# A change to a kernel

A Trainium2 kernel in Tile for eight cores. Each change is traced through the code before it is run; then its result is given, and at the end why.

## The inputs

From the reference program:

~~~python
D_MODEL = 1024
BATCH = 1
SEQ = 512
DEPTH = 1
CHUNK = 64
MIX_WIDTH = D_MODEL
ATTN_WIDTH = MIX_WIDTH // 2
ATTN_HEAD_DIM = 64
ATTN_HEADS = ATTN_WIDTH // ATTN_HEAD_DIM
ATTN_KV_HEADS = max(1, ATTN_HEADS // 4)
ATTN_GROUP = ATTN_HEADS // ATTN_KV_HEADS
WINDOW = 128
WIN_CHUNKS = WINDOW // CHUNK
DN_WIDTH = MIX_WIDTH - ATTN_WIDTH
DN_HEAD_DIM = 128
DN_HEADS = DN_WIDTH // DN_HEAD_DIM
DN_CONV_WIDTH = 4
N_EXPERTS = 32
TOP_K = 4
D_FF = D_MODEL
SWIGLU_LIMIT = 7.0
SWIGLU_ALPHA = 1.702
MOE_BLOCK = 128
NORM_EPS = 1e-6
IN_SIZES = (ATTN_HEADS * ATTN_HEAD_DIM, ATTN_KV_HEADS * ATTN_HEAD_DIM, ATTN_KV_HEADS * ATTN_HEAD_DIM,
            DN_WIDTH, DN_WIDTH, DN_WIDTH, DN_WIDTH, DN_HEADS, DN_HEADS)
IN_WIDTH = sum(IN_SIZES)
IN_SPLITS = tuple(int(s) for s in np.cumsum(IN_SIZES)[:-1])
kernel_name = "hybrid_swa_sink_gdn_moe_block"
~~~

The reference program's inputs, by name, type and shape, before any split over the cores:

~~~text
x: bfloat16 [1, 512, 1024]
norm_mix_w: bfloat16 [1, 1024]
w_in: bfloat16 [1, 1024, 2824]
attn_q_norm_w: bfloat16 [1, 64]
attn_k_norm_w: bfloat16 [1, 64]
attn_sinks: bfloat16 [1, 8]
dn_conv_w: bfloat16 [1, 4, 1536]
dn_a_log: bfloat16 [1, 4]
dn_dt_bias: bfloat16 [1, 4]
dn_out_norm_w: bfloat16 [1, 128]
w_out: bfloat16 [1, 1024, 1024]
norm_ffn_w: bfloat16 [1, 1024]
router_w: bfloat16 [1, 1024, 32]
router_b: bfloat16 [1, 32]
expert_w_gate_up: bfloat16 [1, 32, 1024, 2048]
expert_b_gate_up: bfloat16 [1, 32, 2048]
expert_w_down: bfloat16 [1, 32, 1024, 1024]
expert_b_down: bfloat16 [1, 32, 1024]
~~~

## The kernel

This version passes the check below. Parts that the changes do not touch are left out, as marked.

~~~python
from concourse import mybir, bass
BF = mybir.dt.bfloat16
F = mybir.dt.float32
I32 = mybir.dt.int32
A = mybir.AluOpType
AF = mybir.ActivationFunctionType
X = mybir.AxisListType.X
E8 = ("core_a", "core_b", "hbm")
RG = [list(range(8))]
EPS = 1e-6
C = 128
def input_shard_spec():
    return {
        "expert_w_gate_up": (None, E8, None, None),
        "expert_w_down": (None, E8, None, None),
        "expert_b_gate_up": (None, E8, None),
    }
class Arena:
    def __init__(self, pool, limit):
        self.pool, self.limit, self.held, self.names = pool, limit, [], {}
    def __call__(self, name, shape, dtype, s, e):
        if name in self.names:
            return self.pool.tile(shape, dtype, name=name, tag=name, offset=self.names[name])
        n = 1
        for d in shape[1:]:
            n *= d
        size = -(-n * mybir.dt.size(dtype) // 32) * 32
        self.place(name, size, s, e)
        return self.pool.tile(shape, dtype, name=name, tag=name, offset=self.names[name])
    def place(self, name, size, s, e):
        off = 0
        for o, z, s2, e2 in sorted(self.held):
            if s2 <= e and s <= e2 and o < off + size and off < o + z:
                off = o + z
        assert off + size <= self.limit, (name, off, size, [(q, sum(h[1] for h in self.held if h[2] <= q <= h[3])) for q in range(s, e + 1)])
        self.held.append((off, size, s, e))
        self.names[name] = off
def kernel(tc, ins, outs):
    nc = tc.nc
    V, S, G, T, P = nc.vector, nc.scalar, nc.gpsimd, nc.tensor, nc.sync
# ... lines 41 to 44 left out
    E = mybir.EngineType
    SYNC = mybir.DependencyInfo(mybir.DependencyClass.Sync, mybir.DependencyReason.DATA)
    def merge(gens, until=None):
        while gens:
            for g in list(gens):
                try:
                    next(g)
                except StopIteration:
                    gens.remove(g)
                    if g is until:
                        return
    with tc.sbuf_pool(name="sb", bufs=1) as pool, tc.psum_pool(name="pp", bufs=8) as pp:
        al = Arena(pool, 207 * 1024)
        def ps(dt=F):
            return pp.tile([128, 512] if dt == F else [128, 1024], dt, name="ps", tag="ps")
        spans = {"w00": (0, 60), "w01": (0, 60), "w10": (0, 60), "w11": (0, 52), "w20": (0, 52),
                 "w21": (30, 52), "w02": (30, 60), "w12": (30, 60), "w22": (30, 60)}
        for nm, (s0, e0) in spans.items():
            al.place(nm, 16384, s0, e0)
        for nm, kb, s0 in (
            [("acc", 8, 40), ("S1", 4, 40), ("Sg", 4, 40)]
            + [("y%d_" % e, 2, 40) for e in range(4)]
            + [("sgt%d" % e, 1, 40) for e in range(4)]
            + [("xe0", 2, 40), ("xe1", 2, 40), ("act0", 2, 50), ("act1", 2, 50), ("act2", 2, 50), ("act3", 2, 50), ("ga0", 2, 50), ("ga1", 2, 50), ("eex", 2, 50), ("up", 2, 50)]
        ):
            al.place(nm, kb * 1024, s0, 60)
        x = ins["x"]
        x_sb = al("x_sb", [128, 4, 1024], BF, 0, 10)
        W = al("W", [128, 8, 648], BF, 0, 10)
# ... lines 74 to 85 left out
        rb = al("rb", [64, 32], BF, 0, 39)
        bdn = al("bdn", [32, 1024], BF, 0, 45)
        bcol = al("bcol", [128, 8, 8], BF, 0, 39)
        xo = al("xo", [64, 1024], BF, 0, 39)
# ... lines 90 to 93 left out
        S.dma_start(out=wmix[:], in_=ins["norm_mix_w"][0].rearrange("(p k) -> p k", k=8))
        hd = ap_ // 2
        hf = ap_ % 2
        S.dma_start(out=cw[:, 0:128], in_=cwv[:, bass.ds(hd * 128 + 512, 128)])
        S.dma_start(out=cw[:, 128:256], in_=cwv[:, bass.ds(hd * 128, 128)])
        S.dma_start(out=cw[:, 256:320], in_=cwv[:, bass.ds(hd * 128 + hf * 64 + 1024, 64)])
        S.dma_start(out=cw[:, 320:384], in_=cwv[:, bass.ds(hd * 128 + (1 - hf) * 64 + 1024, 64)])
        hd = sp // 2
        hf = sp % 2
        for t in range(4):
            P.dma_start(out=x_sb[:, t, :], in_=x[0, 128 * t : 128 * (t + 1), :])
            if t == 3:
                P.dma_start(out=W[:, :, 264:392], in_=wv[:, :, bass.ds(hd * 128 + 1280, 128)])
        P.dma_start(out=W[:, :, 392:520], in_=wv[:, :, bass.ds(hd * 128 + 768, 128)])
        P.dma_start(out=W[:, :, 520:584], in_=wv[:, :, bass.ds(hd * 128 + hf * 64 + 1792, 64)])
        P.dma_start(out=W[:, :, 584:648], in_=wv[:, :, bass.ds(hd * 128 + (1 - hf) * 64 + 1792, 64)])
        P.dma_start(out=W[:, :, 0:64], in_=wv[:, :, bass.ds(sp * 64, 64)])
        P.dma_start(out=W[:, :, 64:128], in_=wv[:, :, bass.ds((sp // 4) * 64 + 512, 64)])
        P.dma_start(out=W[:, :, 256:264], in_=wv[:, :, 2816:2824])
        P.dma_start(out=W[:, :, 128:192], in_=wv[:, :, bass.ds((sp // 4) * 64 + 640, 64)])
        P.dma_start(out=W[:, :, 192:256], in_=wv[:, :, bass.ds(hd * 128 + hf * 64 + 2304, 64)])
        P.dma_start(out=par[:, 0:1], in_=ins["dn_a_log"][0, bass.ds(hd, 1)].partition_broadcast(128))
        P.dma_start(out=par[:, 1:2], in_=ins["dn_dt_bias"][0, bass.ds(hd, 1)].partition_broadcast(128))
        P.dma_start(out=wqk2[:, 0:1], in_=ins["attn_q_norm_w"][0].unsqueeze(1))
        P.dma_start(out=wqk2[:, 1:2], in_=ins["attn_k_norm_w"][0].unsqueeze(1))
        P.dma_start(out=sinks[:], in_=ins["attn_sinks"][0, bass.ds(sp, 1)].partition_broadcast(128))
        P.dma_start(out=onw[:], in_=ins["dn_out_norm_w"][0, bass.ds(hf * 64, 64)].partition_broadcast(128))
        wov = ins["w_out"][0]
        P.dma_start(out=wo[0:64, :, :], in_=wov[0:512, :].rearrange("(r p) n -> p r n", p=64))
# ... lines 123 to 125 left out
        P.dma_start(out=wffn[:], in_=ins["norm_ffn_w"][0].partition_broadcast(64))
        P.dma_start(out=rb[:], in_=ins["router_b"][0].partition_broadcast(64))
        P.dma_start(out=xo[:], in_=x[0, bass.ds(sp * 64, 64), :])
        P.dma_start(out=bdn[:], in_=ins["expert_b_down"][0])
        P.dma_start(out=bcol[:], in_=ins["expert_b_gate_up"][0].rearrange("e (a p m) -> p (e a) m", a=2, m=8))
        wgu_d, wd_d = ins["expert_w_gate_up"], ins["expert_w_down"]
        wt = {}
        late = ((0, 2), (3, 0), (3, 1), (1, 2), (2, 2), (3, 2))
        def load_w(e, j, after=None):
            wt[e, j] = w = al(("w00", "w01", "w10")[j] if e == 3 else "w%d%d" % (e, j), [128, 8, 1024], BF, 0, 0)
            src = (
                wgu_d[0, e].rearrange("(p k) n -> p k n", k=8)[:, :, j * 1024 : (j + 1) * 1024]
                if j < 2
                else wd_d[0, e].rearrange("(p k) n -> p k n", k=8)
            )
            n = 8 if (e, j) in late else 4
            for q in range(0, 8, n):
                d = P.dma_start(out=w[:, q : q + n, :], in_=src[:, q : q + n, :])
                if after is not None:
                    tc.add_manual_dep(d.ins, after.ins.name, SYNC)
        for e, j in ((0, 0), (0, 1), (1, 0), (1, 1), (2, 0)):
            load_w(e, j)
        epst = al("epst", [128, 1], F, 0, 60)
        identf = al("identf", [128, 128], F, 0, 60)
        identb = al("identb", [128, 128], BF, 0, 60)
        onesf = al("onesf", [128, 128], F, 0, 60)
        onesb = al("onesb", [128, 128], BF, 0, 60)
        wz = al("wz", [128, 512], BF, 0, 45)
        trile = al("trile", [128, 128], F, 0, 29)
        trib = al("trib", [128, 128], BF, 0, 60)
        selt = al("selt", [128, 4, 64], BF, 0, 60)
        negS = al("negS", [128, 128], BF, 0, 29)
        negI = al("negI", [128, 128], BF, 0, 29)
        blk = al("blk", [128, 3, 128], BF, 0, 29)
        mB = al("mB", [128, 4, 128], BF, 0, 29)
        sel4 = al("sel4", [4, 4, 128], BF, 0, 10)
        neg = al("neg", [1, 64], F, 0, 29)
        iota_i = al("iota_i", [128, C], I32, 0, 10)
        tk_i = al("tk_i", [128, 4, 2], I32, 0, 60)
        tk = al("tk", [128, 4, 2], BF, 0, 60)
        iota1 = al("iota1", [128, C], BF, 0, 60)
        V.memset(onesb[:], 1.0)
        V.memset(wz[:], 0.0)
        V.memset(epst[:], EPS)
        V.memset(neg[:], -1e30)
        G.affine_select(out=identb[:], in_=onesb[:], pattern=[[-1, 128]], compare_op=A.is_equal, fill=0.0, base=0, channel_multiplier=1)
        V.memset(onesf[:], 1.0)
        G.affine_select(out=identf[:], in_=onesf[:], pattern=[[-1, 128]], compare_op=A.is_equal, fill=0.0, base=0, channel_multiplier=1)
        G.affine_select(out=sel4[:], in_=onesb[0:4, :].unsqueeze(1).to_broadcast([4, 4, 128]),
                        pattern=[[-1, 4], [0, 128]], compare_op=A.is_equal, fill=0.0, base=0, channel_multiplier=1)
        pads = [al("pad%d" % g, [128, 516], BF, 0, 19) for g in range(3)]
        for g in range(3):
            V.memset(pads[g][:, 0:3], 0.0)
        G.affine_select(out=trile[:], in_=onesf[:], pattern=[[1, 128]], compare_op=A.is_ge, fill=0.0, base=0, channel_multiplier=-1)
        G.affine_select(out=negS[:], in_=wz[:, 0:128], pattern=[[1, 128]], compare_op=A.is_gt, fill=-1e30, base=0, channel_multiplier=-1)
        G.affine_select(out=negI[:], in_=wz[:, 0:128], pattern=[[1, 128]], compare_op=A.is_ge, fill=-1e30, base=0, channel_multiplier=-1)
        def late_consts():
            G.affine_select(out=trib[:], in_=onesb[:], pattern=[[1, 128]], compare_op=A.is_gt, fill=0.0, base=0, channel_multiplier=-1)
            for i, n in enumerate((2, 8, 32)):
                b3 = blk[:, i, :].rearrange("p (a b) -> p a b", b=n)
                o3 = onesb[:].rearrange("p (a b) -> p a b", b=n)
                G.affine_select(out=b3, in_=o3, pattern=[[-n, 128 // n], [0, n]], compare_op=A.is_ge, fill=0.0, base=0, channel_multiplier=1)
                G.affine_select(out=b3, in_=b3, pattern=[[n, 128 // n], [0, n]], compare_op=A.is_ge, fill=0.0, base=n - 1, channel_multiplier=-1)
# ... lines 189 to 198 left out
        def rsq(o, i, n):
            p = o.shape[0]
            S.activation(o, i, AF.Ln, scale=1.0 / n, bias=epst[0:p, :])
            S.activation(o, o, AF.Exp, scale=-0.5)
        def warm(n):
            pw_ = ps()
            for _ in range(n):
                T.matmul(pw_[:], lhsT=onesb[:], rhs=wz[:], start=True, stop=True)
        def fl(ap):
            return ap.rearrange("p t c -> p (t c)")
        def bc(col4, n):
            return col4.unsqueeze(2).to_broadcast([col4.shape[0], 4, n])
        man = tc.manual_schedule(engines={E.PE, E.Activation, E.DVE, E.Pool})
# ... lines 212 to 223 left out
        def wscale(eng, c0, c1):
            eng.tensor_tensor(Wp[:, :, c0:c1], W[:, :, c0:c1], wmix[:].unsqueeze(2).to_broadcast([128, 8, c1 - c0]), A.mult)
# ... lines 226 to 231 left out
        def evac(eng, t):
            eng(xT[:, :, 128 * t : 128 * (t + 1)], pts[t][:].rearrange("p (k f) -> p k f", k=8))
        def ssq(t):
            if t != 1:
                S.activation(junk[:], x_sb[:, t, :], AF.Square, accum_out=ss[:, t : t + 1])
            else:
                V.scalar_tensor_tensor(out=junk2[:], in0=x_sb[:, t, :], scalar=1.0, in1=x_sb[:, t, :], op0=A.mult, op1=A.mult, accum_out=ss[:, t : t + 1])
# ... lines 239 to 253 left out
        def rowbc(dst, cols, mask=None):
            for t in range(4):
                d = dst[:, 128 * t : 128 * (t + 1)]
                T.matmul(d, lhsT=cols[:, t : t + 1].to_broadcast([128, 128]), rhs=identf[:], start=True, stop=mask is None)
                if mask is not None:
                    T.matmul(d, lhsT=identb[:], rhs=mask[:], start=False, stop=True)
# ... lines 260 to 270 left out
        def proj(g):
            c0 = 264 + 128 * g
            pg = ps()
            pgs.append(pg)
            for k in range(8):
                T.matmul(pg[:], lhsT=Wp[:, k, c0 : c0 + 128], rhs=xT[:, k, :], start=(k == 0), stop=(k == 7))
        def pad_(g):
            V.tensor_tensor(pads[g][:, 3:515], pgs[g][:], Rb[:], A.mult)
        def conv(g):
            pc = ps()
            for j in range(4):
                T.matmul(pc[:], lhsT=diag[:, g, j, :], rhs=pads[g][:, j : j + 512], start=(j == 0), stop=(j == 3))
            S.activation(fT[g][:], pc[:], AF.Silu)
# ... lines 284 to 291 left out
        def attn_norm(t):
            qk = tok[:, t, 0:128]
            sqa = al("sqa%d" % (t % 2), [128, 128], F, 10, 29)
            s2 = ssa[:, 2 * t : 2 * t + 2]
            V.tensor_tensor(sqa[:], qk, qk, A.mult)
            V.tensor_reduce(s2, sqa[:].rearrange("p (a d) -> p a d", a=2), axis=X, op=A.add)
            rsq(s2, s2, 64)
            V.tensor_tensor(qkn[:, t, :].rearrange("p (a d) -> p a d", a=2), qk.rearrange("p (a d) -> p a d", a=2), s2.unsqueeze(2).to_broadcast([128, 2, 64]), A.mult)
        def attn_tr(t):
            if t % 2 == 0:
                aps.append(ps())
            pq = aps[-1]
            c = 128 * (t % 2)
            T.transpose(pq[0:64, c : c + 128], qkn[:, t, 0:64], identf[:])
            T.transpose(pq[0:64, 256 + c : 384 + c], qkn[:, t, 64:128], identf[:])
            if t % 2:
                hl = slice(128 * (t - 1), 128 * (t + 1))
                V.tensor_scalar(aq[:, hl], pq[0:64, 0:256], wqk[:], None, A.mult)
                S.copy(ak[:, hl], pq[0:64, 256:512])
        def tokp(t):
            pt = ps()
            for k in range(8):
                lh = xT[:, k, 128 * t : 128 * (t + 1)]
                T.matmul(pt[:, 0:264], lhsT=lh, rhs=Wp[:, k, 0:264], start=(k == 0), stop=(k == 7), skip_group_check=True)
                if k < 7:
                    T.matmul(pt[:, 0:128], lhsT=lh, rhs=wlo[:, k, :], start=False, stop=False, skip_group_check=True)
                if k == 6:
                    lh7 = xT[:, 7, 128 * t : 128 * (t + 1)]
                    T.matmul(pt[:, 0:128], lhsT=lh7, rhs=wlo[:, 7, :], start=False, stop=False, skip_group_check=True)
            S.activation(tok[:, t, :], pt[:, 0:264], AF.Copy, scale=rs[:, t : t + 1])
# ... lines 322 to 444 left out
        def newt(n):
            return al(n, [128, 2, 128], BF, 20, 29)
        def mm2(p, lh, rh, first=True, last=True):
            for i in range(2):
                T.matmul(p[:, 128 * i : 128 * (i + 1)], lhsT=lh[:, i, :], rhs=rh[:, i, :], start=first and (last or i == 0), stop=last, skip_group_check=True)
        def mmi(p, rh):
            T.matmul(p[:, 0:256], lhsT=identb[:], rhs=fl(rh), start=False, stop=False, skip_group_check=True)
# ... lines 452 to 455 left out
            def msk(eng, dst, i):
                eng.tensor_tensor(dst, Br[:, ts, :], mB[:, i, :].unsqueeze(1).to_broadcast([128, 2, 128]), A.mult)
# ... lines 458 to 504 left out
        def attention():
# ... lines 506 to 544 left out
            PT = al("PT", [128, 4, 128], BF, 20, 29)
            S.copy(fl(PT[:]), pPT[:, 0:512])
            yield
            pO = ps()
# ... lines 549 to 555 left out
        def ogate():
# ... lines 557 to 559 left out
            z4 = tok[:, :, 192:256]
            G.tensor_scalar(ez[:], z4, -80.0, None, A.max)
            G.tensor_tensor(gz[:], z4, onw[:].unsqueeze(1).to_broadcast([128, 4, 64]), A.mult)
            yield
            yield
            S.activation(ez[:], ez[:], AF.Exp, scale=-1.0)
            yield
            S.activation(ez[:], ez[:], AF.Ln, bias=1.0)
            yield
            S.activation(ez[:], ez[:], AF.Exp, scale=-1.0)
            G.tensor_tensor(gz[:], gz[:], ez[:], A.mult)
        gd, ga_ = decay(), attention()
        live = [gd, ga_]
        merge(live, gd)
        live = [solve(0), solve(1), late_decay()] + live + [ogate()]
        merge(live)
        wffp = al("wffp", [64, 8, 128], BF, 20, 39)
        G.tensor_copy(wffp[:], wffn[:].rearrange("p (f k) -> p k f", k=8))
        wfp = wffp[:].rearrange("p k f -> p (k f)")
        rcv = al("rcv", [128, 8, 64], BF, 29, 39)
        hn = [al("hn%d" % i, [128, 4, 512], BF, 29, 49) for i in range(2)]
        gat_ = al("gat_", [128, 4, 32], F, 29, 52)
        col_ = tc.collective(replica_groups=RG, shared_outs=[rcv[:], gat_[:], hn[0][:], hn[1][:]], sems=4)
        cc = col_.__enter__()
        Sf, Sb = None, None
        orr = al("orr", [128, 4], F, 20, 29)
        osb = al("osb", [128, 4, 128], F, 20, 29)
# ... lines 587 to 597 left out
        for t in range(1, 4):
            T.matmul(pw[:, 128 * t : 128 * (t + 1)], lhsT=kw[:, t, :], rhs=xts[t], start=True, stop=True)
        S.activation(fl(wnn[:]), pw[:, 128:512], AF.Copy, scale=-1.0)
        usb = al("usb", [128, 3, 128], F, 20, 29)
        S.copy(fl(usb[:]), pu[:, 128:512])
        snd = al("snd", [128, 8, 64], BF, 20, 29)
        sndv = snd[:].rearrange("p s f -> p (s f)")
        ptr = ps(BF)
        def finish(t0, t1):
            tt = slice(t0, t1)
            o = orr[:, tt]
            rsq(o, o, 128)
            V.tensor_tensor(gz[:, tt, :], osb[:, tt, 0:64], gz[:, tt, :], A.mult)
            V.tensor_tensor(cat[:, tt, 64:128], gz[:, tt, :], o.unsqueeze(2).to_broadcast([128, t1 - t0, 64]), A.mult)
        def flip(t0, t1):
            for t in range(t0, t1):
                T.transpose(ptr[:, 128 * t : 128 * (t + 1)], cat[:, t, :], identb[:])
            S.copy(sndv[:, 128 * t0 : 128 * t1], ptr[:, 128 * t0 : 128 * t1])
        for t in range(4):
# ... lines 617 to 670 left out
        hres = al("hres", [64, 1024], F, 30, 60)
# ... lines 672 to 678 left out
        pth = [ps(), ps()]
        prs = ps()
        plg = ps()
        def wout(k):
            g = k // 4
            for r in range(8):
                mm = T.matmul(pmT[g][:, 64 * (k % 4) : 64 * (k % 4) + 64], lhsT=wov_[:, r, k, :], rhs=rcv[:, r, :], start=False, stop=(r == 7), skip_group_check=True)
            if k % 4 == 3:
                V.tensor_copy(hT[:, 4 * g : 4 * g + 4, :].rearrange("p k f -> p (k f)"), pmT[g][:, 0:256])
                S.activation(sqT[:, 256 * g : 256 * g + 256], pmT[g][:, 0:256], AF.Square)
            return mm
        def sums(g):
            for k in range(4 * g, 4 * g + 4):
                T.matmul(plg[0:64, 0:32], lhsT=hT[:, k, :], rhs=wrf[:, k, :], start=(k == 0), stop=(k == 7))
            for k in range(4 * g, 4 * g + 4):
                T.matmul(prs[0:64, 0:1], lhsT=sqT[:, 64 * k : 64 * k + 64], rhs=onesb[:, 0:1], start=(k == 0), stop=(k == 7))
        def tokmaj(g):
            for k in range(4):
                T.transpose(pth[g][0:64, 128 * k : 128 * k + 128], hT[:, 4 * g + k, :], identf[:])
# ... lines 698 to 706 left out
        load_w(2, 1, after=first)
# ... lines 708 to 718 left out
        V.scalar_tensor_tensor(out=lg[:, 0:32], in0=plg[0:64, 0:32], scalar=rs2[:], in1=rb[:], op0=A.mult, op1=A.add)
        V.max(out=m8[:], in_=lg[:, 0:32])
        V.tensor_scalar(gt[:, 0:1], m8[:, 0:1], -1.0, None, A.mult)
        S.activation(eg[:], lg[:, 0:32], AF.Exp, bias=gt[:, 0:1])
        V.memset(m8[:, 4:8], -3e38)
        V.match_replace(out=mr[:], in_to_replace=m8[:], in_values=lg[:], imm_value=3e38)
        V.scalar_tensor_tensor(out=eg[:], in0=mr[:, 0:32], scalar=3e38, in1=eg[:], op0=A.is_equal, op1=A.mult, accum_out=gt[:, 1:2])
        V.reciprocal(gt[:, 1:2], gt[:, 1:2])
        V.tensor_scalar(pgt_[:], eg[:], gt[:, 1:2], None, A.mult)
        V.scalar_tensor_tensor(out=pay[1][:], in0=pth[1][0:64, :], scalar=rs2[:], in1=wfp[:, 512:1024], op0=A.mult, op1=A.mult)
        for dst, src, i in ((gat_[:], pgt_[:], 1), (hn[0][:], pay[0][:], 2), (hn[1][:], pay[1][:], 3)):
            inc = cc.remote_dma_broadcast_einops(
                dst, src.rearrange_multi_partition("(p t) f -> p t f", t=4), remote_sem=cc.sems[i], repeat="R p t f -> S (R p) t f"
            )
            cc.wait_inc(cc.sems[i], inc, acquire=[dst])
        col_.__exit__(None, None, None)
        pgt = ps()
        T.transpose(pgt[0:32, 0:64], gg[:], identf[0:64, 0:64])
        gT = al("gT", [32, 64], BF, 40, 45)
        S.copy(gT[:], pgt[0:32, 0:64])
        S.preload_act_table_set("sigmoid_and_others")
        warm(3)
        Gm = gat_[:, :, bass.ds(vp * 4, 4)]
        M = al("M", [128, 4, 4], BF, 40, 60)
        V.tensor_scalar(M[:], Gm, 0.0, None, A.is_gt)
        ppos = ps()
        pp3 = ppos[:, 0:16].rearrange("p (t e) -> p t e", t=4)
        for t in range(4):
            T.matmul(pp3, lhsT=trib[:], rhs=M[:, t, :].unsqueeze(1).to_broadcast([128, 4, 4]), start=(t == 0), stop=False, skip_group_check=True)
        for t in range(3):
            T.matmul(pp3[:, t + 1 : 4, :], lhsT=identb[:], rhs=M[:, t, :].unsqueeze(1).to_broadcast([128, 3 - t, 4]), start=False, stop=(t == 2), skip_group_check=True)
        pos = al("pos", [128, 4, 4], F, 40, 60)
        V.scalar_tensor_tensor(out=pos[:], in0=pp3, scalar=1.0, in1=M[:], op0=A.add, op1=A.mult)
        Gmf = al("Gmf", [128, 4, 4], F, 40, 60)
        V.tensor_copy(Gmf[:], Gm)
        warm(2)
        S1 = al("S1", [128, 4, 4, C], BF, 40, 60)
        Sg = al("Sg", [128, 4, 4, C], BF, 40, 60)
        def slots(e):
            for t in range(4):
                G.tensor_scalar(Sg[:, e, t, :], iota1[:], pos[:, t, e : e + 1], Gmf[:, t, e : e + 1], A.is_equal, A.mult)
        slots(0)
        for e in range(4):
            for t in range(4):
                V.tensor_scalar(S1[:, e, t, :], iota1[:], pos[:, t, e : e + 1], None, A.is_equal)
        acc = al("acc", [128, 4, 1024], BF, 40, 60)
        xes = [al("xe%d" % i, [128, 8, C], BF, 40, 60) for i in range(2)]
        acts = [al("act%d" % i, [128, 8, C], BF, 50, 60) for i in range(4)]
        SgT = [al("sgt%d" % e, [C, 4, 128], BF, 40, 60) for e in range(4)]
        Y = [al("y%d_" % e, [C, 1024], BF, 50, 60) for e in range(4)]
        gas = [al("ga%d" % j, [128, 4 * C], F, 50, 60) for j in range(2)]
        ex, up = al("eex", [128, 4 * C], F, 50, 60), al("up", [128, 4 * C], F, 50, 60)
        hn_d = nc.dram_tensor("hn_d", [512, 1024], BF)
        for i in range(2):
            P.dma_start(out=hn_d[:, 512 * i : 512 * i + 512].rearrange("(q t) f -> q t f", t=4), in_=hn[i][:])
        xg = Y
        idx = al("idx", [128, 4], I32, 40, 60)
        def flip_x(e, xe):
            px = ps(BF)
            v = xg[e][:].rearrange("c (k f) -> c k f", k=8)
            for k in range(8):
                T.transpose(px[:, 128 * k : 128 * (k + 1)], v[:, k, :], identb[:])
            n = 4 * C
            V.tensor_copy(xe[:, 0:4, :].rearrange("p k c -> p (k c)"), px[:, 0:n])
            S.copy(xe[:, 4:8, :].rearrange("p k c -> p (k c)"), px[:, n : 2 * n])
        def gather(e, xe, rows=lambda k, t: hn[k // 4][:, t, 128 * (k % 4) : 128 * (k % 4) + 128]):
            for hh in range(2):
                px = ps()
                for k in range(4):
                    for t in range(4):
                        mm = T.matmul(px[:, C * k : C * (k + 1)], lhsT=rows(4 * hh + k, t), rhs=S1[:, e, t, :], start=(t == 0), stop=(t == 3))
                (S.copy if hh else V.tensor_copy)(xe[:, 4 * hh : 4 * hh + 4, :].rearrange("p k c -> p (k c)"), px[:, 0 : 4 * C])
            return mm
        def gate_up(e, w, xe, act, between=lambda: None):
            wgv = w[0][:].rearrange("p k (f m) -> p k m f", m=8)
            wuv = w[1][:].rearrange("p k (f m) -> p k m f", m=8)
            for j in range(2):
                if j:
                    between()
                pgu = []
                for wv_ in (wgv, wuv):
                    pg = ps()
                    for m in range(4):
                        for k in range(8):
                            T.matmul(pg[:, C * m : C * (m + 1)], lhsT=wv_[:, k, 4 * j + m, :], rhs=xe[:, k, :], start=(k == 0), stop=(k == 7))
                    pgu.append(pg)
                ga = gas[j]
                for m in range(4):
                    cl = slice(C * m, C * m + C)
                    V.tensor_scalar(ga[:, cl], pgu[0][:, cl], bcf[:, e, 0, 4 * j + m : 4 * j + m + 1], 7.0, A.add, A.min)
                S.activation(ex[:], ga[:], AF.Sigmoid, scale=1.702)
                for m in range(4):
                    cl = slice(C * m, C * m + C)
                    V.tensor_scalar(up[:, cl], pgu[1][:, cl], bcf[:, e, 1, 4 * j + m : 4 * j + m + 1], -6.0, A.add, A.max)
                V.tensor_tensor(ga[:], ga[:], ex[:], A.mult)
                V.scalar_tensor_tensor(out=act[:, 4 * j : 4 * j + 4, :].rearrange("p m c -> p (m c)"), in0=up[:], scalar=8.0, in1=ga[:], op0=A.min, op1=A.mult)
        def flip_sg(e, sgt):
            pst = ps(BF)
            for t in range(4):
                T.transpose(pst[0:C, 128 * t : 128 * (t + 1)], Sg[:, e, t, :], identb[:])
            S.copy(sgt[:].rearrange("p t c -> p (t c)"), pst[0:C, 0:512])
        def down(wd, act, y):
            py = [ps(), ps()]
            for mh in range(2):
                for hh in range(2):
                    for m in range(4 * mh, 4 * mh + 4):
                        T.matmul(py[hh][0:C, :], lhsT=act[:, m, :], rhs=wd[:, m, 512 * hh : 512 * hh + 512], start=(m == 0), stop=(m == 7))
            for hh in range(2):
                c = 512 * hh
                S.copy(y[:, c : c + 256], py[hh][0:C, 0:256])
                V.tensor_copy(y[:, c + 256 : c + 512], py[hh][0:C, 256:512])
        def scatter(sgt, y):
            for hh in range(2):
                sl = slice(512 * hh, 512 * hh + 512)
                for t in range(4):
                    pz = ps()
                    T.matmul(pz[:], lhsT=sgt[:, t, :], rhs=y[:, sl], start=True, stop=True)
                    V.tensor_tensor(acc[:, t, sl], pz[:], acc[:, t, sl], A.add)
        g0 = gather(0, xes[0])
        pcn = ps()
        for t in range(4):
            T.matmul(pcn[0:1, 0:4], lhsT=onesb[:, 0:1], rhs=M[:, t, :], start=(t == 0), stop=(t == 3))
        cmax = al("cmax", [1, 1], F, 40, 60)
        more = al("more", [1, 1], I32, 40, 60)
        V.tensor_reduce(cmax[:], pcn[0:1, 0:4], axis=X, op=A.max)
        V.tensor_scalar(more[:], cmax[:], float(C), None, A.is_gt)
        pix = ps()
        for e in range(1, 4):
            for t in range(4):
                T.matmul(pix[:, 2 * e : 2 * e + 2], lhsT=S1[:, e, t, :], rhs=tk[:, t, :], start=(e == 1 and t == 0), stop=(e == 3 and t == 3), skip_group_check=True)
        pid = al("pid", [128, 8], F, 40, 60)
        V.tensor_copy(pid[:, 2:8], pix[:, 2:8])
        pi3 = pid[:].rearrange("p (e u) -> p e u", u=2)
        V.tensor_tensor(idx[:, 1:4], pi3[:, 1:4, 0], pi3[:, 1:4, 1], A.add)
        pbs = [ps(), ps()]
        for hh in range(2):
            T.matmul(pbs[hh][0:64, :], lhsT=gT[:], rhs=bdn[:, 512 * hh : 512 * hh + 512], start=True, stop=True)
        id16 = al("id16", [128, 16], F, 40, 45)
        V.tensor_reduce(id16[:], identb[:].rearrange("q (r p) -> q p r", p=16), axis=X, op=A.add)
        for t in range(4):
            V.tensor_copy(selt[:].rearrange("q t (p u) -> q t p u", u=4)[:, t, :, t], id16[:])
        for i in range(2):
            S.copy(hres[:].rearrange("p (f k) -> p k f", k=8)[:, 4 * i : 4 * i + 4, :], pth[i][0:64, :].rearrange("p (k f) -> p k f", k=4))
        for hh in range(2):
            sl = slice(512 * hh, 512 * hh + 512)
            V.tensor_tensor(hres[:, sl], pbs[hh][0:64, :], hres[:, sl], A.add)
        for e in range(1, 4):
            g1 = G.indirect_dma_start(xg[e][:], None, hn_d[:, :], bass.IndirectOffsetOnAxis(ap=idx[:, e : e + 1], axis=0))
            if e == 1:
                g0 = g1
        for e in range(1, 4):
            slots(e)
        G.memset(acc[:], 0.0)
        man.__exit__(None, None, None)
        load_w(0, 2, after=g0)
        def flips(e):
            if e < 3:
                flip_x(e + 1, xes[(e + 1) % 2])
            flip_sg(e, SgT[e])
        for e in range(3):
            gate_up(e, [wt[e, 0], wt[e, 1]], xes[e % 2], acts[e], lambda: flips(e))
            if e == 0:
                load_w(3, 0, after=g0)
                load_w(3, 1, after=g0)
                load_w(1, 2, after=g0)
                load_w(2, 2, after=g0)
            if e == 1:
                load_w(3, 2)
        man = tc.manual_schedule(engines={E.PE, E.Activation, E.DVE, E.Pool})
        man.__enter__()
        gate_up(3, [wt[3, 0], wt[3, 1]], xes[1], acts[3], lambda: flips(3))
        cols = [(0, 512), (512, 768), (768, 1024)]
        np_ = len(cols)
        part = [al("part%d" % i, [128, 4, h - l], BF, 53, 60) for i, (l, h) in enumerate(cols)]
        inb = [al("inb%d" % i, [128, 4, h - l], BF, 53, 60) for i, (l, h) in enumerate(cols)]
        fin = [al("fin%d" % i, [64, h - l], BF, 53, 60) for i, (l, h) in enumerate(cols)]
        gat = [al("gat%d" % i, [64, 8, h - l], BF, 53, 60) for i, (l, h) in enumerate(cols)]
        def dn(q, e):
            l, h = cols[q]
            py = ps()
            for m in range(8):
                T.matmul(py[0:C, 0 : h - l], lhsT=acts[e][:, m, :], rhs=wt[e, 2][:, m, l:h], start=(m == 0), stop=(m == 7))
            mid = (h - l) // 2
            S.copy(Y[e][:, l : l + mid], py[0:C, 0:mid])
            V.tensor_copy(Y[e][:, l + mid : h], py[0:C, mid : h - l])
        _, (m_,) = nc.values_load_multi_w_load_instructions(
            more[:], engines=[E.PE, E.Activation, E.DVE, E.SP], min_val=0, max_val=1, skip_runtime_bounds_check_because="a comparison's 0 or 1"
        )
        over = {E.PE: m_, E.Activation: m_, E.DVE: m_, E.SP: m_}
        dn(0, 0)
        for arm in tc.Switch(over, 2):
            if arm:
                osg = S1[0:C, 1, :, :]
                oact = S1[:, 2:4, :, :].rearrange("p a t c -> p (a t) c") if C == 128 else acts[0][:]
                hnx = al("w00", [128, 8, 1024], BF, 0, 0)
                P.dma_start(out=hnx[:, 0:4, :], in_=hn_d[:, :].rearrange("(q t) f -> q t f", t=4))
                for p in range(1, 512 // C):
                    for o in range(4):
                        ws = []
                        for j, nm in enumerate(("w11", "w20", "w21")):
                            w = al(nm, [128, 8, 1024], BF, 0, 0)
                            ws.append(w)
                            src = (
                                wgu_d[0, o].rearrange("(p k) n -> p k n", k=8)[:, :, j * 1024 : (j + 1) * 1024]
                                if j < 2
                                else wd_d[0, o].rearrange("(p k) n -> p k n", k=8)
                            )
                            P.dma_start(out=w[:], in_=src)
                        for t in range(4):
                            V.tensor_scalar(S1[:, 0, t, :], iota1[:], float(C * p), pos[:, t, o : o + 1], A.add, A.is_equal)
                            V.tensor_scalar(Sg[:, 0, t, :], S1[:, 0, t, :], Gmf[:, t, o : o + 1], None, A.mult)
                        gather(0, xes[0], lambda k, t: hnx[:, t, 128 * k : 128 * k + 128])
                        gate_up(o, ws, xes[0], oact)
                        flip_sg(0, osg)
                        down(ws[2], oact, Y[1])
                        scatter(osg, Y[1])
            dn(0, 1)
        def scat(q):
            l, h = cols[q]
            for t in range(4):
                pz = ps()
                for e in range(4):
                    T.matmul(pz[:, 0 : h - l], lhsT=SgT[e][:, t, :], rhs=Y[e][:, l:h], start=(e == 0), stop=(e == 3))
                V.tensor_tensor(part[q][:, t, :], pz[:, 0 : h - l], acc[:, t, l:h], A.add)
        col_ = tc.collective(replica_groups=RG, shared_outs=[u[:] for u in inb + gat], sems=2 * np_)
        cc = col_.__enter__()
        def send(q):
            inc = cc.remote_dma_broadcast_einops(inb[q][:], part[q][:], remote_sem=cc.sems[q], rearrange="R (S p) t n -> S (R p) t n")
            cc.wait_inc(cc.sems[q], inc, acquire=[inb[q][:]])
        def owner(q):
            l, h = cols[q]
            pz = ps()
            for t in range(4):
                T.matmul(pz[0:64, 0 : h - l], lhsT=selt[:, t, :], rhs=inb[q][:, t, :], start=(t == 0), stop=(t == 3))
            V.tensor_tensor(fin[q][:], pz[0:64, 0 : h - l], hres[:, l:h], A.add)
            inc = cc.remote_dma_broadcast_einops(gat[q][:], fin[q][:], remote_sem=cc.sems[np_ + q], repeat="R p f -> S p R f")
            cc.wait_inc(cc.sems[np_ + q], inc, acquire=[gat[q][:]])
            P.dma_start(out=out[0].rearrange("(r p) d -> p r d", p=64)[:, :, l:h], in_=gat[q][:])
        for q, e in ((0, 2), (1, 0), (0, 3), (1, 1)):
            dn(q, e)
        scat(0)
        send(0)
        for q, e in ((1, 2), (1, 3), (2, 0)):
            dn(q, e)
        owner(0)
        scat(1)
        send(1)
        for e in range(1, 4):
            dn(2, e)
        owner(1)
        scat(2)
# ... lines 970 to 974 left out
~~~

## The check

Each version is built for the chip and then run in the instruction-level simulator with its race detector on. The run must end, and the outputs must be finite and agree with the reference within bounds. A version can fail by a data race, a semaphore race, a deadlock, NaN or inf, wrong values, a read of memory that it has not written, or a refusal by the build. The simulator fills memory that was never written with NaN and refuses most reads of bytes that still belong to an earlier tile. Tile gives a tile its slot at its first write; tiles of one tag take their slots in the order in which the code first writes them, while other ready work may be reordered; a deadlock over slots is found when the kernel is built.

## Change 1, to the kernel above

~~~diff
--- before.py
+++ after.py
@@ -9,6 +9,7 @@
 RG = [list(range(8))]
 EPS = 1e-6
 C = 128
+LIM = (96.0, 112.0)
 def input_shard_spec():
     return {
         "expert_w_gate_up": (None, E8, None, None),
@@ -62,7 +63,7 @@
         for nm, (s0, e0) in spans.items():
             al.place(nm, 16384, s0, e0)
         for nm, kb, s0 in (
-            [("acc", 8, 40), ("S1", 4, 40), ("Sg", 4, 40)]
+            [("hn0", 4, 29), ("hn1", 4, 29)] + [("acc", 8, 40), ("S1", 4, 40), ("Sg", 4, 40)]
             + [("y%d_" % e, 2, 40) for e in range(4)]
             + [("sgt%d" % e, 1, 40) for e in range(4)]
             + [("xe0", 2, 40), ("xe1", 2, 40), ("act0", 2, 50), ("act1", 2, 50), ("act2", 2, 50), ("act3", 2, 50), ("ga0", 2, 50), ("ga1", 2, 50), ("eex", 2, 50), ("up", 2, 50)]
@@ -129,10 +130,11 @@
         P.dma_start(out=bdn[:], in_=ins["expert_b_down"][0])
         P.dma_start(out=bcol[:], in_=ins["expert_b_gate_up"][0].rearrange("e (a p m) -> p (e a) m", a=2, m=8))
         wgu_d, wd_d = ins["expert_w_gate_up"], ins["expert_w_down"]
+        wbuf = {nm: al(nm, [128, 8, 1024], BF, 0, 0) for nm in spans}
         wt = {}
         late = ((0, 2), (3, 0), (3, 1), (1, 2), (2, 2), (3, 2))
         def load_w(e, j, after=None):
-            wt[e, j] = w = al(("w00", "w01", "w10")[j] if e == 3 else "w%d%d" % (e, j), [128, 8, 1024], BF, 0, 0)
+            wt[e, j] = w = wbuf[("w00", "w01", "w10")[j] if e == 3 else "w%d%d" % (e, j)]
             src = (
                 wgu_d[0, e].rearrange("(p k) n -> p k n", k=8)[:, :, j * 1024 : (j + 1) * 1024]
                 if j < 2
@@ -146,13 +148,13 @@
         for e, j in ((0, 0), (0, 1), (1, 0), (1, 1), (2, 0)):
             load_w(e, j)
         epst = al("epst", [128, 1], F, 0, 60)
-        identf = al("identf", [128, 128], F, 0, 60)
+        identf = al("identf", [128, 128], F, 0, 48)
         identb = al("identb", [128, 128], BF, 0, 60)
-        onesf = al("onesf", [128, 128], F, 0, 60)
+        onesf = al("onesf", [128, 128], F, 0, 39)
         onesb = al("onesb", [128, 128], BF, 0, 60)
         wz = al("wz", [128, 512], BF, 0, 45)
         trile = al("trile", [128, 128], F, 0, 29)
-        trib = al("trib", [128, 128], BF, 0, 60)
+        trib = al("trib", [128, 128], BF, 0, 48)
         selt = al("selt", [128, 4, 64], BF, 0, 60)
         negS = al("negS", [128, 128], BF, 0, 29)
         negI = al("negI", [128, 128], BF, 0, 29)
@@ -577,7 +579,7 @@
         G.tensor_copy(wffp[:], wffn[:].rearrange("p (f k) -> p k f", k=8))
         wfp = wffp[:].rearrange("p k f -> p (k f)")
         rcv = al("rcv", [128, 8, 64], BF, 29, 39)
-        hn = [al("hn%d" % i, [128, 4, 512], BF, 29, 49) for i in range(2)]
+        hn = [al("hn%d" % i, [128, 4, 512], BF, 29, 60) for i in range(2)]
         gat_ = al("gat_", [128, 4, 32], F, 29, 52)
         col_ = tc.collective(replica_groups=RG, shared_outs=[rcv[:], gat_[:], hn[0][:], hn[1][:]], sems=4)
         cc = col_.__enter__()
@@ -750,46 +752,63 @@
         pos = al("pos", [128, 4, 4], F, 40, 60)
         V.scalar_tensor_tensor(out=pos[:], in0=pp3, scalar=1.0, in1=M[:], op0=A.add, op1=A.mult)
         Gmf = al("Gmf", [128, 4, 4], F, 40, 60)
+        pcn = ps()
+        for t in range(4):
+            T.matmul(pcn[0:1, 0:4], lhsT=onesb[:, 0:1], rhs=M[:, t, :], start=(t == 0), stop=(t == 3))
+        cmax = al("cmax", [1, 4], F, 40, 60)
+        cls = al("cls", [1, 1], I32, 40, 60)
+        V.tensor_reduce(cmax[:, 0:1], pcn[0:1, 0:4], axis=X, op=A.max)
+        V.tensor_scalar(cmax[:, 1:2], cmax[:, 0:1], LIM[0], None, A.is_le)
+        V.tensor_scalar(cmax[:, 2:3], cmax[:, 0:1], LIM[1], 2.0, A.is_gt, A.mult)
+        V.scalar_tensor_tensor(out=cmax[:, 3:4], in0=cmax[:, 0:1], scalar=float(C), in1=cmax[:, 1:2], op0=A.is_gt, op1=A.add)
+        V.tensor_tensor(cls[:], cmax[:, 2:3], cmax[:, 3:4], A.add)
         V.tensor_copy(Gmf[:], Gm)
-        warm(2)
         S1 = al("S1", [128, 4, 4, C], BF, 40, 60)
         Sg = al("Sg", [128, 4, 4, C], BF, 40, 60)
         def slots(e):
             for t in range(4):
                 G.tensor_scalar(Sg[:, e, t, :], iota1[:], pos[:, t, e : e + 1], Gmf[:, t, e : e + 1], A.is_equal, A.mult)
-        slots(0)
-        for e in range(4):
+        def picks(e):
             for t in range(4):
                 V.tensor_scalar(S1[:, e, t, :], iota1[:], pos[:, t, e : e + 1], None, A.is_equal)
+        picks(0)
         acc = al("acc", [128, 4, 1024], BF, 40, 60)
         xes = [al("xe%d" % i, [128, 8, C], BF, 40, 60) for i in range(2)]
         acts = [al("act%d" % i, [128, 8, C], BF, 50, 60) for i in range(4)]
         SgT = [al("sgt%d" % e, [C, 4, 128], BF, 40, 60) for e in range(4)]
         Y = [al("y%d_" % e, [C, 1024], BF, 50, 60) for e in range(4)]
         gas = [al("ga%d" % j, [128, 4 * C], F, 50, 60) for j in range(2)]
-        ex, up = al("eex", [128, 4 * C], F, 50, 60), al("up", [128, 4 * C], F, 50, 60)
+        ex_, up_ = al("eex", [128, 4 * C], F, 50, 60), al("up", [128, 4 * C], F, 50, 60)
         hn_d = nc.dram_tensor("hn_d", [512, 1024], BF)
         for i in range(2):
             P.dma_start(out=hn_d[:, 512 * i : 512 * i + 512].rearrange("(q t) f -> q t f", t=4), in_=hn[i][:])
         xg = Y
         idx = al("idx", [128, 4], I32, 40, 60)
-        def flip_x(e, xe):
+        pid = al("pid", [128, 8], F, 40, 60)
+        id16 = al("id16", [128, 16], F, 40, 60)
+        pbs = [ps(), ps()]
+        for hh in range(2):
+            T.matmul(pbs[hh][0:64, :], lhsT=gT[:], rhs=bdn[:, 512 * hh : 512 * hh + 512], start=True, stop=True)
+        for i in range(2):
+            S.copy(hres[:].rearrange("p (f k) -> p k f", k=8)[:, 4 * i : 4 * i + 4, :], pth[i][0:64, :].rearrange("p (k f) -> p k f", k=4))
+        wt.update({(e, j): wbuf[("w00", "w01", "w10")[j] if e == 3 else "w%d%d" % (e, j)] for e in range(4) for j in range(3)})
+        def flip_x(e, xe, n):
             px = ps(BF)
             v = xg[e][:].rearrange("c (k f) -> c k f", k=8)
             for k in range(8):
                 T.transpose(px[:, 128 * k : 128 * (k + 1)], v[:, k, :], identb[:])
-            n = 4 * C
-            V.tensor_copy(xe[:, 0:4, :].rearrange("p k c -> p (k c)"), px[:, 0:n])
-            S.copy(xe[:, 4:8, :].rearrange("p k c -> p (k c)"), px[:, n : 2 * n])
-        def gather(e, xe, rows=lambda k, t: hn[k // 4][:, t, 128 * (k % 4) : 128 * (k % 4) + 128]):
+            p3 = px[:].rearrange("p (k c) -> p k c", k=8)
+            V.tensor_copy(xe[:, 0:4, 0:n], p3[:, 0:4, 0:n])
+            S.copy(xe[:, 4:8, 0:n], p3[:, 4:8, 0:n])
+        def gather(e, xe, n, rows=lambda k, t: hn[k // 4][:, t, 128 * (k % 4) : 128 * (k % 4) + 128]):
             for hh in range(2):
                 px = ps()
                 for k in range(4):
                     for t in range(4):
-                        mm = T.matmul(px[:, C * k : C * (k + 1)], lhsT=rows(4 * hh + k, t), rhs=S1[:, e, t, :], start=(t == 0), stop=(t == 3))
-                (S.copy if hh else V.tensor_copy)(xe[:, 4 * hh : 4 * hh + 4, :].rearrange("p k c -> p (k c)"), px[:, 0 : 4 * C])
+                        mm = T.matmul(px[:, n * k : n * (k + 1)], lhsT=rows(4 * hh + k, t), rhs=S1[:, e, t, 0:n], start=(t == 0), stop=(t == 3))
+                (S.copy if hh else V.tensor_copy)(xe[:, 4 * hh : 4 * hh + 4, 0:n], px[:, 0 : 4 * n].rearrange("p (k c) -> p k c", k=4))
             return mm
-        def gate_up(e, w, xe, act, between=lambda: None):
+        def gate_up(e, w, xe, act, n, between=lambda: None):
             wgv = w[0][:].rearrange("p k (f m) -> p k m f", m=8)
             wuv = w[1][:].rearrange("p k (f m) -> p k m f", m=8)
             for j in range(2):
@@ -800,18 +819,18 @@
                     pg = ps()
                     for m in range(4):
                         for k in range(8):
-                            T.matmul(pg[:, C * m : C * (m + 1)], lhsT=wv_[:, k, 4 * j + m, :], rhs=xe[:, k, :], start=(k == 0), stop=(k == 7))
+                            T.matmul(pg[:, n * m : n * (m + 1)], lhsT=wv_[:, k, 4 * j + m, :], rhs=xe[:, k, 0:n], start=(k == 0), stop=(k == 7))
                     pgu.append(pg)
-                ga = gas[j]
+                ga, ex, up = gas[j][:, 0 : 4 * n], ex_[:, 0 : 4 * n], up_[:, 0 : 4 * n]
                 for m in range(4):
-                    cl = slice(C * m, C * m + C)
+                    cl = slice(n * m, n * m + n)
                     V.tensor_scalar(ga[:, cl], pgu[0][:, cl], bcf[:, e, 0, 4 * j + m : 4 * j + m + 1], 7.0, A.add, A.min)
-                S.activation(ex[:], ga[:], AF.Sigmoid, scale=1.702)
+                S.activation(ex, ga, AF.Sigmoid, scale=1.702)
                 for m in range(4):
-                    cl = slice(C * m, C * m + C)
+                    cl = slice(n * m, n * m + n)
                     V.tensor_scalar(up[:, cl], pgu[1][:, cl], bcf[:, e, 1, 4 * j + m : 4 * j + m + 1], -6.0, A.add, A.max)
-                V.tensor_tensor(ga[:], ga[:], ex[:], A.mult)
-                V.scalar_tensor_tensor(out=act[:, 4 * j : 4 * j + 4, :].rearrange("p m c -> p (m c)"), in0=up[:], scalar=8.0, in1=ga[:], op0=A.min, op1=A.mult)
+                V.tensor_tensor(ga, ga, ex, A.mult)
+                V.scalar_tensor_tensor(out=act[:, 4 * j : 4 * j + 4, 0:n], in0=up.rearrange("p (m c) -> p m c", m=4), scalar=8.0, in1=ga.rearrange("p (m c) -> p m c", m=4), op0=A.min, op1=A.mult)
         def flip_sg(e, sgt):
             pst = ps(BF)
             for t in range(4):
@@ -834,59 +853,6 @@
                     pz = ps()
                     T.matmul(pz[:], lhsT=sgt[:, t, :], rhs=y[:, sl], start=True, stop=True)
                     V.tensor_tensor(acc[:, t, sl], pz[:], acc[:, t, sl], A.add)
-        g0 = gather(0, xes[0])
-        pcn = ps()
-        for t in range(4):
-            T.matmul(pcn[0:1, 0:4], lhsT=onesb[:, 0:1], rhs=M[:, t, :], start=(t == 0), stop=(t == 3))
-        cmax = al("cmax", [1, 1], F, 40, 60)
-        more = al("more", [1, 1], I32, 40, 60)
-        V.tensor_reduce(cmax[:], pcn[0:1, 0:4], axis=X, op=A.max)
-        V.tensor_scalar(more[:], cmax[:], float(C), None, A.is_gt)
-        pix = ps()
-        for e in range(1, 4):
-            for t in range(4):
-                T.matmul(pix[:, 2 * e : 2 * e + 2], lhsT=S1[:, e, t, :], rhs=tk[:, t, :], start=(e == 1 and t == 0), stop=(e == 3 and t == 3), skip_group_check=True)
-        pid = al("pid", [128, 8], F, 40, 60)
-        V.tensor_copy(pid[:, 2:8], pix[:, 2:8])
-        pi3 = pid[:].rearrange("p (e u) -> p e u", u=2)
-        V.tensor_tensor(idx[:, 1:4], pi3[:, 1:4, 0], pi3[:, 1:4, 1], A.add)
-        pbs = [ps(), ps()]
-        for hh in range(2):
-            T.matmul(pbs[hh][0:64, :], lhsT=gT[:], rhs=bdn[:, 512 * hh : 512 * hh + 512], start=True, stop=True)
-        id16 = al("id16", [128, 16], F, 40, 45)
-        V.tensor_reduce(id16[:], identb[:].rearrange("q (r p) -> q p r", p=16), axis=X, op=A.add)
-        for t in range(4):
-            V.tensor_copy(selt[:].rearrange("q t (p u) -> q t p u", u=4)[:, t, :, t], id16[:])
-        for i in range(2):
-            S.copy(hres[:].rearrange("p (f k) -> p k f", k=8)[:, 4 * i : 4 * i + 4, :], pth[i][0:64, :].rearrange("p (k f) -> p k f", k=4))
-        for hh in range(2):
-            sl = slice(512 * hh, 512 * hh + 512)
-            V.tensor_tensor(hres[:, sl], pbs[hh][0:64, :], hres[:, sl], A.add)
-        for e in range(1, 4):
-            g1 = G.indirect_dma_start(xg[e][:], None, hn_d[:, :], bass.IndirectOffsetOnAxis(ap=idx[:, e : e + 1], axis=0))
-            if e == 1:
-                g0 = g1
-        for e in range(1, 4):
-            slots(e)
-        G.memset(acc[:], 0.0)
-        man.__exit__(None, None, None)
-        load_w(0, 2, after=g0)
-        def flips(e):
-            if e < 3:
-                flip_x(e + 1, xes[(e + 1) % 2])
-            flip_sg(e, SgT[e])
-        for e in range(3):
-            gate_up(e, [wt[e, 0], wt[e, 1]], xes[e % 2], acts[e], lambda: flips(e))
-            if e == 0:
-                load_w(3, 0, after=g0)
-                load_w(3, 1, after=g0)
-                load_w(1, 2, after=g0)
-                load_w(2, 2, after=g0)
-            if e == 1:
-                load_w(3, 2)
-        man = tc.manual_schedule(engines={E.PE, E.Activation, E.DVE, E.Pool})
-        man.__enter__()
-        gate_up(3, [wt[3, 0], wt[3, 1]], xes[1], acts[3], lambda: flips(3))
         cols = [(0, 512), (512, 768), (768, 1024)]
         np_ = len(cols)
         part = [al("part%d" % i, [128, 4, h - l], BF, 53, 60) for i, (l, h) in enumerate(cols)]
@@ -901,22 +867,61 @@
             mid = (h - l) // 2
             S.copy(Y[e][:, l : l + mid], py[0:C, 0:mid])
             V.tensor_copy(Y[e][:, l + mid : h], py[0:C, mid : h - l])
+        ALL = [E.PE, E.Activation, E.DVE, E.Pool, E.SP]
         _, (m_,) = nc.values_load_multi_w_load_instructions(
-            more[:], engines=[E.PE, E.Activation, E.DVE, E.SP], min_val=0, max_val=1, skip_runtime_bounds_check_because="a comparison's 0 or 1"
+            cls[:], engines=ALL, min_val=0, max_val=3, skip_runtime_bounds_check_because="one of four classes"
         )
-        over = {E.PE: m_, E.Activation: m_, E.DVE: m_, E.SP: m_}
-        dn(0, 0)
-        for arm in tc.Switch(over, 2):
-            if arm:
+        for arm in tc.Switch({g: m_ for g in ALL}, 4):
+            n = (int(LIM[1]), int(LIM[0]), C, C)[arm]
+            slots(0)
+            if n < C:
+                for a_ in acts:
+                    G.memset(a_[:, :, n:C], 0.0)
+            for e in range(1, 4):
+                picks(e)
+            gather(0, xes[0], n)
+            pix = ps()
+            for e in range(1, 4):
+                for t in range(4):
+                    T.matmul(pix[:, 2 * e : 2 * e + 2], lhsT=S1[:, e, t, :], rhs=tk[:, t, :], start=(e == 1 and t == 0), stop=(e == 3 and t == 3), skip_group_check=True)
+            V.tensor_copy(pid[:, 2:8], pix[:, 2:8])
+            pi3 = pid[:].rearrange("p (e u) -> p e u", u=2)
+            V.tensor_tensor(idx[:, 1:4], pi3[:, 1:4, 0], pi3[:, 1:4, 1], A.add)
+            for e in range(1, 4):
+                g1 = G.indirect_dma_start(xg[e][:], None, hn_d[:, :], bass.IndirectOffsetOnAxis(ap=idx[:, e : e + 1], axis=0))
+                if e == 1:
+                    g0 = g1
+            load_w(0, 2, after=g0)
+            for e in range(1, 4):
+                slots(e)
+            G.memset(acc[:], 0.0)
+            V.tensor_reduce(id16[:], identb[:].rearrange("q (r p) -> q p r", p=16), axis=X, op=A.add)
+            for t in range(4):
+                V.tensor_copy(selt[:].rearrange("q t (p u) -> q t p u", u=4)[:, t, :, t], id16[:])
+            for hh in range(2):
+                sl = slice(512 * hh, 512 * hh + 512)
+                V.tensor_tensor(hres[:, sl], pbs[hh][0:64, :], hres[:, sl], A.add)
+            def flips(e):
+                if e < 3:
+                    flip_x(e + 1, xes[(e + 1) % 2], n)
+                flip_sg(e, SgT[e])
+            for e in range(4):
+                gate_up(e, [wt[e, 0], wt[e, 1]], xes[e % 2], acts[e], n, lambda: flips(e))
+                if e == 0:
+                    for o, j in ((3, 0), (3, 1), (1, 2), (2, 2)):
+                        load_w(o, j, after=g0)
+                if e == 1:
+                    load_w(3, 2)
+            if arm == 3:
                 osg = S1[0:C, 1, :, :]
                 oact = S1[:, 2:4, :, :].rearrange("p a t c -> p (a t) c") if C == 128 else acts[0][:]
-                hnx = al("w00", [128, 8, 1024], BF, 0, 0)
+                hnx = wbuf["w00"]
                 P.dma_start(out=hnx[:, 0:4, :], in_=hn_d[:, :].rearrange("(q t) f -> q t f", t=4))
                 for p in range(1, 512 // C):
                     for o in range(4):
                         ws = []
                         for j, nm in enumerate(("w11", "w20", "w21")):
-                            w = al(nm, [128, 8, 1024], BF, 0, 0)
+                            w = wbuf[nm]
                             ws.append(w)
                             src = (
                                 wgu_d[0, o].rearrange("(p k) n -> p k n", k=8)[:, :, j * 1024 : (j + 1) * 1024]
@@ -927,11 +932,12 @@
                         for t in range(4):
                             V.tensor_scalar(S1[:, 0, t, :], iota1[:], float(C * p), pos[:, t, o : o + 1], A.add, A.is_equal)
                             V.tensor_scalar(Sg[:, 0, t, :], S1[:, 0, t, :], Gmf[:, t, o : o + 1], None, A.mult)
-                        gather(0, xes[0], lambda k, t: hnx[:, t, 128 * k : 128 * k + 128])
-                        gate_up(o, ws, xes[0], oact)
+                        gather(0, xes[0], C, lambda k, t: hnx[:, t, 128 * k : 128 * k + 128])
+                        gate_up(o, ws, xes[0], oact, C)
                         flip_sg(0, osg)
-                        down(ws[2], oact, Y[1])
-                        scatter(osg, Y[1])
+                        down(ws[2], oact, Y[0])
+                        scatter(osg, Y[0])
+            dn(0, 0)
             dn(0, 1)
         def scat(q):
             l, h = cols[q]
~~~

### Trace

1. Hunks in diff order.
- `LIM = (96.0, 112.0)`: new constant.
- `hn0` and `hn1` are placed up front at 4 KiB each from 29; later `hn` names 29..60.
- `wbuf`: one tile per weight name. `load_w`, `hnx` and the overflow `w` use it instead of a new `al` tile.
- Spans: `identf` 0..48, `onesf` 0..39, `trib` 0..48.
- `pcn`, `cmax` and the new `cls` move up; `warm(2)` goes; `picks(0)` is split out; `slots(0)` moves.
- `id16` gets span 40..60; `pbs` matmuls and `hres` copies move up, ahead of the new branch; `wt.update` is added.
- `flip_x`, `gather` and `gate_up` take a width `n`.
- The straight-line expert work, with one `man.__exit__` and one `__enter__`, goes.
- The two-way Switch becomes four-way over five engines and holds gather, indirect DMAs, weight loads and all `gate_up` calls. Overflow uses `Y[0]`; `dn(0, 0)` and `dn(0, 1)` follow in each arm.

2. Class arithmetic. `cmax[:, 1:2]` is (max <= 96). `cmax[:, 2:3]` is 2 times (max > 112). `cmax[:, 3:4]` is (max > 128) plus column 1. `cls` is column 2 plus column 3.
Max 90: 0 + 0 + 1 = 1, n = 96. Max 100: 0, n = 112. Max 120: 2, n = 128. Max 140: 2 + 1 = 3, n = 128 with overflow. `(int(LIM[1]), int(LIM[0]), C, C)[arm]` is 112, 96, 128, 128, so the index order agrees. The values are exact in int32 and within `max_val=3`. All columns are written before being read; the chain is DVE reads of DVE writes, which Tile orders.

3. Can a chosen token fall outside n? `pos` is (prefix + 1) times M, compared with `iota1`. The comparison at the `if arm == 3` overflow uses `float(C * p)` added to `iota1`, a shift by `C` per pass; with the + 1 in `pos`, slots likely count from 1. With max <= 96 every pos is at most 96, which is column 95 of `0:n`. No token is lost.

4. Columns n..127. `gather` writes `xe[:, .., 0:n]` and `gate_up` reads `xe[:, k, 0:n]`. Last m at n = 112: `pg[:, 336:448]`, inside one bank of 512. `ga`, `ex` and `up` are cut to 4n = 448, and `up` and `ga` are rearranged to m = 4, c = 112; `act[:, 4j:4j+4, 0:n]` has the same shape.
`dn` reads `acts[e][:, m, :]` in full, 128 columns. Who writes 112..127? `G.memset(a_[:, :, n:C], 0.0)` for all four, in every arm with n < C. Y rows 112..127 are then zero, and Sg holds zeros there too. No NaN enters by this path.
For arms with n = 128 the `gate_up` writes cover all of `act`. In overflow `oact` is S1[:, 2:4], written over its full 128 columns.

5. Accumulation flags. Each 4-matmul (or 8) group finishes before the next group's `start` in the same bank, and the next start clears bits but not data, as the Trainium skill's PSUM page states. Moving the boundary from 128k to 112k changes nothing in that.

6. Weight aliasing. `wt[3, 0]` is w00, `wt[3, 1]` w01, `wt[3, 2]` w10. Trip e = 0: `gate_up(0)` reads w00 and w01, then `load_w(3, 0)` and `load_w(3, 1)` write them. Trip e = 1 reads w10 and w11, then `load_w(3, 2)` writes w10. Trip e = 2 reads w20 and w21. Trip e = 3 reads w00 and w01 with the new contents. One tile per buffer means these are write-after-read dependencies on the same tile, tracked by Tile.
Tracing arm 1 after arm 0, the dictionary still names the right buffer, since `wt.update` and `load_w` apply the same mapping. Is `wt[3, 0]` read before loading in any arm? Each arm issues its own loads, so no.
Overflow then writes w00, w11, w20, w21 after their readers; `dn` needs w02, w12, w22 and w10, none of which overflow touches.

7. Y reuse. Overflow now goes through `Y[0]`. `xg` is Y, but gathers fill only Y[1..3], and `flip_x` reads those at e = 0, 1, 2. `dn(0, 0)` writes columns 0..511 of Y[0] after the overflow; columns 512..1023 come from `dn(1, 0)` and `dn(2, 0)` later. `scatter` reads Y[0] before that. Nothing still needed is overwritten.

8. Space. Nine weights take 147456 bytes; hn 8192; acc, S1, Sg 16384; y 8192; sgt 4096; xe 4096; act 8192; ga, eex, up 8192. Sum 204800 against 211968, leaving 7168 at 50..52.
Printed tenants: epst 32, identb 256, onesb 256, selt 512, tk_i 32, tk 32, iota1 256, hres 4096, M 32, pos 64, Gmf 64, cmax 32, cls 32, idx 32, pid 32, id16 64, gat_ 512: 6336. That leaves 832 for names in left-out lines; `bcf` (four experts by 2 by 8, fp32 if so) would be 256. `identf` and `trib` now end at 48 and can share the act area, which starts at 50. The total cannot be closed on printed lines, but nothing printed exceeds it. part, inb, fin and gat need 8 + 8 + 2 + 16 = 34 KiB from 53; w11, w20, w21 are adjacent at 48..96 KiB and end at 52.

9. Shortened lifetimes. Printed uses of `identf` after 40: the `pgt` transpose, before the branch. `trib`: `ppos`, before. `bdn` and `gT` (to 45): the `pbs` matmuls, before the branch. `gat_` (to 52): M and Gmf, before. `id16`, formerly to 45, is now used beside live acts and was widened to 60. `hn` is read inside the arms, and its span reaches 60 in reserved bytes. Each is consistent.

10. PSUM slots. `pbs` is written before the Switch and read by the `hres` add inside every arm; at worst two of eight banks stay held through all arms. `pth` is copied out before the branch on ScalarE, a copy that does not depend on `pbs`. Inside an arm `gate_up` needs two banks, then `flip_x` one, `flip_sg` one, then two more: six at most if nothing were freed, and readers follow in code order. `down` takes two and `scatter` one at a time. No cycle shows with six banks.

11. Schedule context. One exit and one re-entry are both removed, so the nesting balances. Four engines now follow code order throughout, which is a valid serial order. `load_w(…, after=g0)` takes g0 from the same arm, so no wait crosses arms.

12. Pool joins the Switch: `ALL` includes Pool, and `m_` is loaded for it, so slots, memsets and indirect DMAs branch with the others. The Pool compute ops touch SBUF only; `G.memset` on acts and acc is legal. `hn_d` is written before the branch and gathered in it, a DRAM dependency as before. Columns idx[:, 1:4] and pid[:, 2:8] are written before being read.

13. Tiles first written inside arm 0 and read after the Switch: acts, w02, w12, w22, SgT, acc, selt. Every arm writes all of them, so the data exists whichever arm runs. How slots obtained in one arm serve the others rests on the builder; the Trainium skill does not say. No printed line shows a fault there.

14. Left-out parts (attention, decay, late_consts, late_decay, ogate, solve, and the tail) are not guessed at; no printed line refers to the removed `more` or `over`.

15. Weighing: no certain fault was found. The riskiest new access is `dn` reading all 128 columns of `acts` when only n are computed; `G.memset(a_[:, :, n:C], 0.0)` closes it. The residual risks are arena space and tiles born inside an arm. The forecast is that the version passes.

Verdict before the run: it passes the check (chance of passing: 69 in 100).

### Result

The version passed the check.

## Why change 1 passed

A near version deadlocked:

~~~text
concourse.bass_interp.DeadlockException: Deadlock detected!
Tile act3_1221 (needed by I-1272, InstMemset from kernel.py::879) is waiting for a slot of tag 'act3' (without tag= or offset=, a tile's tag is its name) of pool 'sb' (bufs=1); live tiles on the bytes of that tag's free slots: hn0_898.
Tile ga0_1230 (needed by I-1432, InstTensorScalarPtr from kernel.py::827) is waiting for a slot of tag 'ga0' (without tag= or offset=, a tile's tag is its name) of pool 'sb' (bufs=1); live tiles on the bytes of that tag's free slots: hn0_898.
If tiles on the same bytes must be live at the same time, give one of them other bytes, for example with offset= or a larger ring window.
[cut]
~~~

From that version to this one:

~~~diff
--- before.py
+++ after.py
@@ -64,5 +64,5 @@
             al.place(nm, 16384, s0, e0)
         for nm, kb, s0 in (
-            [("acc", 8, 40), ("S1", 4, 40), ("Sg", 4, 40)]
+            [("hn0", 4, 29), ("hn1", 4, 29)] + [("acc", 8, 40), ("S1", 4, 40), ("Sg", 4, 40)]
             + [("y%d_" % e, 2, 40) for e in range(4)]
             + [("sgt%d" % e, 1, 40) for e in range(4)]
@@ -149,11 +149,11 @@
             load_w(e, j)
         epst = al("epst", [128, 1], F, 0, 60)
-        identf = al("identf", [128, 128], F, 0, 60)
+        identf = al("identf", [128, 128], F, 0, 48)
         identb = al("identb", [128, 128], BF, 0, 60)
-        onesf = al("onesf", [128, 128], F, 0, 60)
+        onesf = al("onesf", [128, 128], F, 0, 39)
         onesb = al("onesb", [128, 128], BF, 0, 60)
         wz = al("wz", [128, 512], BF, 0, 45)
         trile = al("trile", [128, 128], F, 0, 29)
-        trib = al("trib", [128, 128], BF, 0, 60)
+        trib = al("trib", [128, 128], BF, 0, 48)
         selt = al("selt", [128, 4, 64], BF, 0, 60)
         negS = al("negS", [128, 128], BF, 0, 29)
@@ -580,5 +580,5 @@
         wfp = wffp[:].rearrange("p k f -> p (k f)")
         rcv = al("rcv", [128, 8, 64], BF, 29, 39)
-        hn = [al("hn%d" % i, [128, 4, 512], BF, 29, 49) for i in range(2)]
+        hn = [al("hn%d" % i, [128, 4, 512], BF, 29, 60) for i in range(2)]
         gat_ = al("gat_", [128, 4, 32], F, 29, 52)
         col_ = tc.collective(replica_groups=RG, shared_outs=[rcv[:], gat_[:], hn[0][:], hn[1][:]], sems=4)
~~~

The place most likely to break is `hn0`. The change moves `gather(0, xes[0], n)` into each of the four Switch arms, so `hn[0]` still has readers in the last arm. Arm 0 meanwhile writes phase-50 tiles such as `act3` and `ga0` for the first time.

With bufs=1, a tile on shared bytes gets its slot only once the earlier tile there is released, and a release depends on all accessors; the message and the Tile rules give this. In the near version `hn` was placed at 29..49, after `act3` and `ga0` had been placed from 50, so the Arena could put it on their bytes. The message shows it: `act3` (the `InstMemset`) and `ga0` wait, with `hn0_898` live. The `ga0` write comes after arm 0's own gather; `hn0` is written before the Switch and read inside it, so it likely keeps its bytes until the Switch ends. Code written later cannot release the tile that arm 0 needs.

The deciding line here is `("hn0", 4, 29), ("hn1", 4, 29)` in the list that calls `al.place(nm, kb * 1024, s0, 60)`. It reserves both names for 29..60, so no phase-50 name can share them. The later `29, 60` is then inert, because `al` returns the stored offset for a known name. The shorter `identf`, `onesf` and `trib` spans return space. In the original kernel `hn` was last read by the gather before the branch.

On a chip. No chip run of this version is shown, and a pass in the simulator leaves that open.

The trace in hindsight. The forecast was right. Step 9 came closest: "`hn` is read inside the arms, and its span reaches 60 in reserved bytes". It treated that as a matter of space and did not say that readers inside the arms can keep `hn0` live while arm 0 asks for `act3` and `ga0`. Step 13 left slots across arms to the builder, and step 8 could not total the left-out names; the pass settles both for this build. The sums recount: 204800 bytes of large tiles, 6336 of printed small ones, 832 spare. Step 13's list is wrong in two names. The copies in the arm write only `[:, t, :, t]` of `selt`, while `owner` reads all of it, so a left-out line must write the rest before the branch and `selt` is not first written in arm 0. It also omits `Y`, which no printed line writes before arm 0 and which `scat` reads after the Switch. Neither slip changes the forecast.

To carry over. When readers of a tile written before a Switch move into its arms, check that no tile first written in an arm shares its bytes, since the readers inside may keep it live until the Switch ends; look at the span given at the first placement, because later spans for that name are ignored.
